# A change to a kernel

A Trainium2 kernel in Tile. Each change is traced through the code before it is run; then its result is given, and at the end why.

## The inputs

From the reference program:

~~~python
D_MODEL = 1024
BATCH = 1
SEQ = 256
DEPTH = 1
HEAD_DIM = 64
MIX_WIDTH = D_MODEL
RWKV_WIDTH = MIX_WIDTH // 2
MOBA_WIDTH = MIX_WIDTH - RWKV_WIDTH
RWKV_HEADS = RWKV_WIDTH // HEAD_DIM
MOBA_HEADS = MOBA_WIDTH // HEAD_DIM
DECAY_LORA = max(32, int(round(1.8 * D_MODEL ** 0.5 / 32)) * 32)
AAA_LORA = max(32, int(round(1.8 * D_MODEL ** 0.5 / 32)) * 32)
GATE_LORA = max(32, int(round(0.6 * D_MODEL ** 0.8 / 32)) * 32)
RWKV_LN_EPS = 64e-5
RWKV_PROJ = 3 * RWKV_WIDTH + DECAY_LORA + AAA_LORA + GATE_LORA
MOBA_PROJ = 3 * MOBA_WIDTH
IN_COLS = RWKV_PROJ + MOBA_PROJ
MOBA_BLOCK = 256
MOBA_TOPK = 3
MOBA_QUERY_CHUNK = 16
N_EXPERTS = 32
TOP_K = 4
D_FF = D_MODEL
SWIGLU_LIMIT = 7.0
SWIGLU_ALPHA = 1.702
EXPERT_ROWS = 128
NORM_EPS = 1e-6
kernel_name = 'hybrid_rwkv7_moba_moe_adaln_block'
~~~

The reference program's inputs, by name, type and shape:

~~~text
x: float32 [1, 256, 1024]
c: float32 [1, 1024]
w_ada: float32 [1, 1024, 6144]
b_ada: float32 [1, 6144]
norm1_g: float32 [1, 1024]
w_in: float32 [1, 1024, 3360]
rwkv_mu: float32 [1, 1824]
rwkv_w0: float32 [1, 512]
rwkv_w_up: float32 [1, 64, 512]
rwkv_a0: float32 [1, 512]
rwkv_a_up: float32 [1, 64, 512]
rwkv_g_up: float32 [1, 160, 512]
rwkv_k_k: float32 [1, 512]
rwkv_k_a: float32 [1, 512]
rwkv_r_k: float32 [1, 8, 64]
rwkv_ln_g: float32 [1, 512]
rwkv_ln_b: float32 [1, 512]
q_norm_g: float32 [1, 64]
k_norm_g: float32 [1, 64]
w_out: float32 [1, 1024, 1024]
norm2_g: float32 [1, 1024]
w_router: float32 [1, 1024, 32]
b_router: float32 [1, 32]
w_gate_up: float32 [1, 32, 1024, 2048]
b_gate_up: float32 [1, 32, 2048]
w_down: float32 [1, 32, 1024, 1024]
b_down: float32 [1, 32, 1024]
~~~

## The kernel

This version passes the check below. Parts that the changes do not touch are left out, as marked.

~~~python
import math
from contextlib import ExitStack
import numpy as np
import concourse.bass as bass
import concourse.tile as tile
from concourse import mybir
from concourse.bass import ds
import concourse._compat as _compat
def _warn_once_fixed(msg, *args, **kwargs):
    kwargs.pop("level", None)
_compat.warn_once_per_call_stack = _warn_once_fixed
_compat.log.warn_once_per_call_stack = _warn_once_fixed
bass.log.warn_once_per_call_stack = _warn_once_fixed
F32 = mybir.dt.float32
I32 = mybir.dt.int32
AF = mybir.ActivationFunctionType
ALU = mybir.AluOpType
AX = mybir.AxisListType
PSUM = bass.MemoryType.PSUM
D = 1024
T = 256
KC = 8
NE = 32
SL = 64
DECAY = math.exp(-0.5)
NORM_EPS = 1e-6
LN_EPS = 64e-5
_CST = {}
def _consts():
    cols = []
    def put(name, a):
        a = np.asarray(a, np.float32)
        _CST[name] = (sum(x.shape[1] for x in cols), a.shape[1])
        cols.append(a)
    p = np.arange(128)
    s = p % 64
    j = np.arange(64)
    put("ident", np.eye(128))
    put("tri", (p[:, None] < p[None, :]))
    put("iota", np.broadcast_to(j[None, :], (128, 64)))
    put("ones", np.ones((128, 1)))
    strict = (s[:, None] < j[None, :]).astype(np.float32)
    incl = (s[:, None] <= j[None, :]).astype(np.float32)
    lo = (p < 64)[:, None]
    put("mgb", np.where(lo, np.hstack([strict, incl]), np.hstack([incl, strict])))
    put("mkg", np.where(lo, np.hstack([incl, strict]), np.hstack([strict, incl])))
    for l in range(1, 6):
        b = 2 ** l
        m = (s[:, None] // (2 * b) == j[None, :] // (2 * b)) & ((s // b) % 2 == 1)[:, None] & ((j // b) % 2 == 0)[None, :]
        put(f"lev{l}", -m.astype(np.float32))
    put("lev0", -((s[:, None] % 2 == 1) & (j[None, :] == s[:, None] - 1)).astype(np.float32))
    put("id64", (s[:, None] == j[None, :]))
    k = np.arange(256)
    d2 = (k[None, :] - 128 - p[:, None]).astype(np.float32)
    d1 = (np.arange(128)[None, :] - p[:, None]).astype(np.float32)
    dd = np.hstack([d2, d1])
    put("dist", np.where(dd > 0, np.float32(-1e30), dd))
    put("reset", np.broadcast_to((k % 64 != 0)[None, :], (128, 256)))
    put("blk", (p[:, None] // 64 == p[None, :] // 64))
    put("blk2", (p[:, None] // 64 == np.arange(2)[None, :]))
    return np.ascontiguousarray(np.hstack(cols))
_CONST = _consts()
NKEEP = 128 + 128 + 64 + 1
NU = 22
_ROWS = {}
_n = 0
for _name, _r in (("c", 8), ("norm1_g", 8), ("norm2_g", 8), ("rwkv_mu", 15), ("rwkv_w0", 4), ("rwkv_a0", 4),
                  ("rwkv_k_k", 4), ("rwkv_k_a", 4), ("rwkv_r_k", 4), ("q_norm_g", 1), ("k_norm_g", 1)):
    _ROWS[_name] = (_n, _r)
    _n += _r
NROW = _n
def body(ctx, tc, cst, x, c, w_ada, b_ada, norm1_g, w_in, rwkv_mu, rwkv_w0, rwkv_w_up, rwkv_a0, rwkv_a_up, rwkv_g_up,
         rwkv_k_k, rwkv_k_a, rwkv_r_k, rwkv_ln_g, rwkv_ln_b, q_norm_g, k_norm_g, w_out, norm2_g, w_router, b_router,
         w_gate_up, b_gate_up, w_down, b_down, out, dbg=None, stop=99):
    nc = tc.nc
    mm = nc.tensor.matmul
    tr = nc.tensor.transpose
    act = nc.scalar.activation
    V = nc.vector
    G = nc.gpsimd
    cp = ctx.enter_context(tc.tile_pool(name="cp", bufs=1))
    up = ctx.enter_context(tc.tile_pool(name="up", bufs=NU))
    sm = ctx.enter_context(tc.tile_pool(name="sm", bufs=2))
    pp = ctx.enter_context(tc.tile_pool(name="pp", bufs=1, space=PSUM))
    def U(name):
        return up.tile([128, 2048], F32, name=name, tag="u")
    def S2(name, dims=None):
        t = sm.tile([128, 512], F32, name=name, tag="s2", bufs=8)
        return t
    def PA(name):
        return pp.tile([128, 2, 512], F32, name=name, tag="A", bufs=2)
    def PB(name):
        return pp.tile([128, 512], F32, name=name, tag="B", bufs=4)
    def dump(name, t):
        if dbg is not None and name in dbg:
            nc.gpsimd.dma_start(out=dbg[name], in_=t)
    def dram(ap, offset, dims):
        return bass.AP(tensor=ap.tensor, offset=ap.offset + offset, ap=dims)
    X = U("X").rearrange("p (t d) -> p t d", t=2)
    for t in range(2):
        nc.sync.dma_start(out=X[:, t, :], in_=x[0, t * 128:(t + 1) * 128, :])
    CK = cp.tile([128, NKEEP], F32, name="cst_k")
    CH = U("cst_h")
    pack = cp.tile([128, 128], F32, name="pack")
    V.memset(pack, 0.0)
    nc.scalar.dma_start(out=CK, in_=cst[:, 0:NKEEP])
    nc.scalar.dma_start(out=CH[:, 0:cst.shape[1] - NKEEP], in_=cst[:, NKEEP:])
    for name, ap in (("c", c), ("norm1_g", norm1_g), ("norm2_g", norm2_g), ("rwkv_mu", rwkv_mu), ("rwkv_w0", rwkv_w0),
                     ("rwkv_a0", rwkv_a0), ("rwkv_k_k", rwkv_k_k), ("rwkv_k_a", rwkv_k_a), ("rwkv_r_k", rwkv_r_k)):
        r0, n = _ROWS[name]
        size = int(np.prod(ap.shape))
        full = size // 128
        nc.scalar.dma_start(out=pack[r0:r0 + full, :], in_=dram(ap, 0, [[128, full], [1, 128]]))
        if size % 128:
            nc.scalar.dma_start(out=pack[r0 + full:r0 + full + 1, 0:size % 128],
                                in_=dram(ap, full * 128, [[128, 1], [1, size % 128]]))
    for name, ap in (("q_norm_g", q_norm_g), ("k_norm_g", k_norm_g)):
        nc.scalar.dma_start(out=pack[_ROWS[name][0]:_ROWS[name][0] + 1, :].rearrange("p (a b) -> p a b", a=2),
                            in_=dram(ap, 0, [[64, 1], [0, 2], [1, 64]]))
    def cc(name, lo=0, n=None):
        o, w = _CST[name]
        b = o + lo
        e = o + (w if n is None else lo + n)
        return CK[:, b:e] if o < NKEEP else CH[:, b - NKEEP:e - NKEEP]
    ident = cc("ident")
    ones = cc("ones")
    plan = []
    def q(name, fills):
        plan.append((name, fills))
    def ada(g, k):
        return lambda t: nc.sync.dma_start(out=t, in_=w_ada[0, k * 128:(k + 1) * 128, g * 2048:(g + 1) * 2048])
    for k in range(KC):
        q(("ada", 0, k), ada(0, k))
    def win(c0, w):
        def f(t):
            nc.sync.dma_start(out=t.rearrange("p (k n) -> p k n", k=KC)[:, :, 0:w],
                              in_=w_in[0, :, c0:c0 + w].rearrange("(k p) n -> p k n", p=128))
        return f
    def winm(c0, h):
        def f(t):
            nc.sync.dma_start(out=t.rearrange("p (k n) -> p k n", k=4),
                              in_=w_in[0, h * 512:(h + 1) * 512, c0:c0 + 512].rearrange("(k p) n -> p k n", p=128))
        return f
    for name, c0 in (("lo", 1536), ("k0", 512), ("k1", 768), ("r0", 0), ("r1", 256), ("v0", 1024), ("v1", 1280)):
        q(("win", name), win(c0, 256))
    for i, name in enumerate("qkv"):
        for h in range(2):
            q(("winm", name, h), winm(1824 + 512 * i, h))
    for g in (1, 2):
        for k in range(KC):
            q(("ada", g, k), ada(g, k))
    def wom(i):
        return lambda t: nc.sync.dma_start(out=t.rearrange("p (k n) -> p k n", k=2),
                                           in_=w_out[0, 512 + 256 * i:768 + 256 * i, :].rearrange("(k p) n -> p k n", p=128))
    def wor(i):
        def f(t):
            for half in range(2):
                hh = 1 - half
                nc.sync.dma_start(
                    out=t[:, half * 1024:(half + 1) * 1024],
                    in_=dram(w_out, (4 * i + hh) * 64 * D, [[128 * D, 2], [D, 64], [1, D]]))
        return f
    for i in range(2):
        q(("wo", "m", i), wom(i))
    for i in range(2):
        q(("wo", "r", i), wor(i))
    def gu(e, k):
        return lambda t: nc.sync.dma_start(out=t, in_=w_gate_up[0, e, k * 128:(k + 1) * 128, :])
    def dn(e, i):
        return lambda t: nc.sync.dma_start(out=t.rearrange("p (k n) -> p k n", k=2),
                                           in_=w_down[0, e, i * 256:(i + 1) * 256, :].rearrange("(k p) n -> p k n", p=128))
    for e in range(NE):
        for k in range(KC):
            q(("gu", e, k), gu(e, k))
        if e:
            for i in range(4):
                q(("dn", e - 1, i), dn(e - 1, i))
    for i in range(4):
        q(("dn", NE - 1, i), dn(NE - 1, i))
    S = {"next": 0, "head": 2, "peak": 2}
    W = {}
    def load_next():
        name, f = plan[S["next"]]
        t = U("w_" + "_".join(str(z) for z in name))
        f(t)
        W[name] = t
        S["next"] += 1
    def pump():
        while S["next"] < len(plan) and len(W) + max(S["head"], S["peak"]) < NU:
            load_next()
    def done(name):
        W.pop(name)
        pump()
    def need(name):
        while name not in W:
            assert len(W) + S["head"] < NU, ("no slot", name)
            load_next()
        return W[name]
    def take(name):
        S["head"] += 1
        assert len(W) + S["head"] <= NU, (name, S, list(W))
        return U(name)
    def drop(n=1, peak=None):
        S["head"] -= n
        if peak is not None:
            S["peak"] = peak
        pump()
    S["peak"] = 16
    pump()
    wm = take("wm")
# ... lines 211 to 215 left out
    nc.scalar.dma_start(out=wg[0:32, 1, :], in_=rwkv_g_up[0, 128:160, :])
    wx = wm[:, 1536:1792].rearrange("p (k n) -> p k n", k=KC)
    nc.scalar.dma_start(out=wx, in_=w_in[0, :, 1792:1824].rearrange("(k p) n -> p k n", p=128))
    lor = take("lor")
# ... lines 220 to 228 left out
    wr = cp.tile([128, KC, NE], F32, name="wr")
    nc.scalar.dma_start(out=wr, in_=w_router[0].rearrange("(k p) n -> p k n", p=128))
    br = cp.tile([128, NE], F32, name="br")
    nc.scalar.dma_start(out=br, in_=dram(b_router, 0, [[0, 128], [1, NE]]))
    bgu = cp.tile([128, 512], F32, name="bgu")
    for i in range(4):
        nc.scalar.dma_start(out=bgu[32 * i:32 * i + 32, :], in_=b_gate_up[0, :, i * 512:(i + 1) * 512])
    pk = PB("pk")
    tr(pk[:, 0:128], pack, ident)
    par = cp.tile([128, 128], F32, name="par")
    V.tensor_copy(par, pk[:, 0:128])
    def pr(name, i=0):
        return par[:, _ROWS[name][0] + i:_ROWS[name][0] + i + 1]
    def prs(name):
        r0, n = _ROWS[name]
        return par[:, r0:r0 + n]
    sc = cp.tile([128, KC], F32, name="sc")
    act(sc, prs("c"), AF.Sigmoid)
    V.tensor_tensor(out=sc, in0=sc, in1=prs("c"), op=ALU.mult)
    omu = cp.tile([128, 15], F32, name="omu")
    V.tensor_scalar(omu, prs("rwkv_mu"), -1.0, 1.0, op0=ALU.mult, op1=ALU.add)
    oka = cp.tile([128, 4], F32, name="oka")
    V.tensor_scalar(oka, prs("rwkv_k_a"), -1.0, 1.0, op0=ALU.mult, op1=ALU.add)
    qg = cp.tile([128, 1], F32, name="qg")
    V.tensor_scalar(qg, pr("q_norm_g"), 0.125, None, op0=ALU.mult)
    mhalf = cp.tile([128, 1], F32, name="mhalf")
    V.memset(mhalf, -0.5)
    def mods(g):
        a = take(f"acc{g}")
        G.memset(a, 0.0)
        nc.scalar.dma_start(out=a[0:1, :], in_=b_ada[0:1, g * 2048:(g + 1) * 2048])
        for k in range(KC):
            w = need(("ada", g, k))
            V.scalar_tensor_tensor(a, w, sc[:, k:k + 1], a, op0=ALU.mult, op1=ALU.add)
            done(("ada", g, k))
        return a
    def columns(a, lo, n, name):
        ps = PB("pcol")
        for i in range(n):
            mm(ps[:, i:i + 1], a[:, lo + i * 128:lo + (i + 1) * 128], ones, start=True, stop=True)
        r = cp.tile([128, n], F32, name=name)
        V.tensor_copy(r, ps[:, 0:n])
        return r
    def rms(t, src, dst):
        ss = sm.tile([128, 2], F32, name="rss")
        act(dst, src, AF.Square, accum_out=ss[:, 0:1])
        V.tensor_scalar(ss[:, 0:1], ss[:, 0:1], 1.0 / D, NORM_EPS, op0=ALU.mult, op1=ALU.add)
        G.tensor_tensor(out=ss[:, 1:2], in0=ss[:, 0:1], in1=mhalf, op=ALU.pow)
        V.tensor_scalar(dst, src, ss[:, 1:2], None, op0=ALU.mult)
    hT = take("hT").rearrange("p (k t) -> p k t", k=KC)
    xn = take("xn").rearrange("p (t d) -> p t d", t=2)
    for t in range(2):
# ... lines 281 to 296 left out
    A1 = cp.tile([128, KC], F32, name="A1")
# ... lines 298 to 305 left out
    def project(dst, lhs, mcol, rows=128, ps=None):
        ps = PB("pj")
        for k in range(KC):
            mm(ps[0:rows, 0:256], lhs(k), hT[:, k, :], start=(k == 0), stop=(k == KC - 1))
        sh = shifts[nsh[0] % 2]
        nsh[0] += 1
        act(sh[0:rows, 1:257], ps[0:rows, 0:256], AF.Copy, scale=pr("rwkv_mu", mcol)[0:rows])
        V.scalar_tensor_tensor(dst, ps[0:rows, 0:256], omu[0:rows, mcol:mcol + 1], sh[0:rows, 0:256], op0=ALU.mult, op1=ALU.add)
    def wv(name):
        return need(("win", name)).rearrange("p (k n) -> p k n", k=KC)
    KR = take("kr").rearrange("p (a b t) -> p a b t", a=2, b=4)
    kraw, r = KR[:, 0], KR[:, 1]
    VS = take("vs").rearrange("p (a b t) -> p a b t", a=2, b=4)
    v, sg = VS[:, 0], VS[:, 1]
    AB = take("ab").rearrange("p (a b t) -> p a b t", a=2, b=4)
# ... lines 321 to 333 left out
        ps = PA("pz")
# ... lines 335 to 344 left out
    CE = take("ce").rearrange("p (a b t) -> p a b t", a=2, b=4)
    cs, En = CE[:, 0], CE[:, 1]
    EB = take("eb").rearrange("p (a b t) -> p a b t", a=2, b=4)
# ... lines 348 to 351 left out
    lbias = cp.tile([128, 1], F32, name="lbias")
    V.memset(lbias, 8.0 * math.log(2.0))
    for i in range(2):
        ps = PB("pn")
# ... lines 356 to 358 left out
        act(o, o, AF.Ln, scale=65536.0)
    for i in range(2):
        o = rn[:, 2 * i:2 * i + 2, :]
        act(o, o, AF.Exp, scale=-0.5, bias=lbias)
# ... lines 363 to 381 left out
    BK = take("bk").rearrange("p (b c a n) -> p b c a n", a=2, b=4, c=4)
    hs = [slice(0, 64), slice(64, 128)]
    KRG = [take(f"krg{h}").rearrange("p (b c n) -> p b c n", b=4, c=4) for h in range(2)]
# ... lines 385 to 392 left out
    V.tensor_tensor(out=kp, in0=kp, in1=kraw, op=ALU.mult)
    V.tensor_tensor(out=aa, in0=aa, in1=kk, op=ALU.mult)
# ... lines 395 to 409 left out
    drk = cp.tile([128, 4, 2], F32, name="drk")
    for p in range(4):
        V.tensor_scalar(drk[:, p, :], cc("blk2"), pr("rwkv_r_k", p), None, op0=ALU.mult)
    dec = cp.tile([128, 4, 4], F32, name="dec")
# ... lines 414 to 418 left out
    bon = cp.tile([128, 4, 4], F32, name="bon")
    ps = PB("pbon")
# ... lines 421 to 428 left out
    BV = take("bv").rearrange("p (a c b n) -> p a c b n", a=2, c=4, b=4)
    bv, ysb = BV[:, 0], BV[:, 1]
    for i in range(2):
        ps = PB("pvt")
# ... lines 433 to 448 left out
    XZ = take("xz").rearrange("p (a n) -> p a n", a=2)
    Xi = XZ[:, 0, :].rearrange("p (b g c n) -> p b g c n", b=4, g=2, c=2)
    Zi = XZ[:, 1, :].rearrange("p (h b n) -> p h b n", h=2, b=8)
    YT = take("yt").rearrange("p (a n) -> p a n", a=2)
    Yi = YT[:, 0, :].rearrange("p (b g h n) -> p b g h n", b=4, g=2, h=2)
    TT = YT[:, 1, :].rearrange("p (b c n) -> p b c n", b=4, c=4)
    GB = take("gb").rearrange("p (b c n) -> p b c n", b=4, c=4)
    SB = take("sb").rearrange("p (b c h n) -> p b c h n", b=4, c=4, h=2)
    for i in range(4):
        ps = PB("pg")
# ... lines 459 to 461 left out
        V.tensor_tensor(out=GB[:, i], in0=ps.rearrange("p (c n) -> p c n", c=4), in1=cc("mgb")[:, None, :].to_broadcast([128, 4, 128]), op=ALU.mult)
    for i in range(2):
        ps = PB("pa0")
# ... lines 465 to 469 left out
        V.tensor_tensor(out=xv, in0=ps.rearrange("p (c n) -> p c n", c=8), in1=cc("lev0")[:, None, :].to_broadcast([128, 8, 64]), op=ALU.mult)
        V.tensor_tensor(out=xv, in0=xv, in1=cc("id64")[:, None, :].to_broadcast([128, 8, 64]), op=ALU.add)
    for i in range(4):
        ps = PB("pg")
# ... lines 474 to 481 left out
        ps = PB("psb")
# ... lines 483 to 486 left out
    def flip():
        for i in range(2):
            ps = PB("pyt")
            for j in range(4):
                p, g = 2 * i + j // 2, j % 2
                tr(ps[:, j * 128:(j + 1) * 128], Xi[:, p, g, :, :].rearrange("p c n -> p (c n)"), ident)
            act(Yi[:, 2 * i:2 * i + 2].rearrange("p b g h n -> p (b g h n)"), ps, AF.Copy)
# ... lines 494 to 520 left out
        ps = PB("ptt")
# ... lines 522 to 539 left out
    for c_ in range(4):
# ... lines 541 to 556 left out
        if c_ < 3:
            pst = PB("pst")
            for p in range(4):
                for hh in range(2):
                    mm(pst[hs[hh], p * 64:p * 64 + 64], SB[:, p, c_, hh, :], RS2[:, p, c_, hh, :], start=True, stop=True)
            for hh in range(2):
                pv = pst[hs[hh], 0:256].rearrange("p (b n) -> p b n", b=4)
                o = RS1[hs[hh], :, c_ + 1, hh, :]
                V.tensor_tensor(out=o, in0=pv, in1=RS1[hs[hh], :, c_, hh, :], op=ALU.add)
                V.tensor_tensor(out=o, in0=o, in1=dec[hs[hh], c_, :, None].to_broadcast([64, 4, 64]), op=ALU.mult)
        for p in range(4):
            for hh in range(2):
                mm(psw[hs[1 - hh], hh, p * 64:p * 64 + 64], GB[hs[hh], p, c_, ro[hh]:ro[hh] + 64], RS2[hs[hh], p, c_, hh, :], start=False, stop=True, skip_group_check=True)
        y = ysb[:, c_]
        act(y[64:128], psw[64:128, 0, 0:256].rearrange("p (b n) -> p b n", b=4), AF.Copy)
        V.tensor_copy(y[0:64], psw[0:64, 1, 0:256].rearrange("p (b n) -> p b n", b=4))
        st = sm.tile([128, 3, 4], F32, name="gst")
        ysq = S2("ysq")[:, 0:256].rearrange("p (b n) -> p b n", b=4)
        V.tensor_reduce(out=st[:, 0, :], in_=y, axis=AX.X, op=ALU.add)
        V.scalar_tensor_tensor(y, st[:, 0, :, None].to_broadcast([128, 4, 64]), -1.0 / 64, y, op0=ALU.mult, op1=ALU.add)
        act(ysq, y, AF.Square)
        V.tensor_reduce(out=st[:, 1, :], in_=ysq, axis=AX.X, op=ALU.add)
        V.tensor_scalar(st[:, 1, :], st[:, 1, :], 1.0 / 64, LN_EPS, op0=ALU.mult, op1=ALU.add)
        G.tensor_tensor(out=st[:, 2, :], in0=st[:, 1, :], in1=mhalf.to_broadcast([128, 4]), op=ALU.pow)
        V.tensor_tensor(out=y, in0=y, in1=st[:, 2, :, None].to_broadcast([128, 4, 64]), op=ALU.mult)
        V.tensor_tensor(out=y, in0=y, in1=lng, op=ALU.mult)
        V.tensor_tensor(out=y, in0=y, in1=bv[:, c_], op=ALU.add)
        ps = PB("pyo")
        for b_ in range(2):
            tr(ps[:, b_ * 128:(b_ + 1) * 128], y[:, 2 * b_:2 * b_ + 2, :].rearrange("p b n -> p (b n)"), ident)
        tok = slice(c_ * 64, c_ * 64 + 64)
        V.tensor_tensor(out=yT[:, :, :, tok], in0=ps[:, 0:256].rearrange("p (b h t) -> p b h t", b=2, h=2), in1=gT[:, :, :, tok], op=ALU.mult)
    dump("yT", yT)
    drop(10, peak=9)
    if stop <= 1:
        return
    QK = take("qk").rearrange("p (a t n) -> p a t n", a=2, t=2)
    MV = take("mv").rearrange("p (a t n) -> p a t n", a=2, t=2)
    vt, msq = MV[:, 0], MV[:, 1]
    QKT = take("qkt").rearrange("p (a b t) -> p a b t", a=2, b=4)
    mst = cp.tile([128, 2, 2, 8], F32, name="mst")
    for i, name in enumerate("qkv"):
        ps = [PB("pm0"), PB("pm1")]
        for k in range(KC):
            w = need(("winm", name, k // 4)).rearrange("p (k n) -> p k n", k=4)
            for t in range(2):
                mm(ps[t], hT[:, k, t * 128:(t + 1) * 128], w[:, k % 4, :], start=(k == 0), stop=(k == KC - 1))
            if k % 4 == 3:
                done(("winm", name, k // 4))
        for t in range(2):
            if i == 2:
                act(vt[:, t, :], ps[t], AF.Copy)
            else:
                act(QK[:, i, t, :], ps[t], AF.Copy)
                act(msq[:, t, :], ps[t], AF.Square)
                V.tensor_reduce(out=mst[:, t, i, :], in_=msq[:, t, :].rearrange("p (h n) -> p h n", h=8), axis=AX.X, op=ALU.add)
                V.tensor_scalar(mst[:, t, i, :], mst[:, t, i, :], 1.0 / 64, NORM_EPS, op0=ALU.mult, op1=ALU.add)
                G.tensor_tensor(out=mst[:, t, i, :], in0=mst[:, t, i, :], in1=mhalf.to_broadcast([128, 8]), op=ALU.pow)
                qv = QK[:, i, t, :].rearrange("p (h n) -> p h n", h=8)
                V.tensor_tensor(out=qv, in0=qv, in1=mst[:, t, i, :, None].to_broadcast([128, 8, 64]), op=ALU.mult)
                pt = PB("pqt")
                for p in range(4):
                    tr(pt[:, p * 128:(p + 1) * 128], QK[:, i, t, p * 128:(p + 1) * 128], ident)
                act(QKT[:, i, :, t * 128:(t + 1) * 128], pt.rearrange("p (b t) -> p b t", b=4), AF.Copy,
                    scale=(qg if i == 0 else pr("k_norm_g")))
    drop(2)
    ym = take("ym").rearrange("p (a b t) -> p a b t", a=2, b=4)[:, 0]
    for p in range(4):
        ps = PA("ps")
        for hh in range(2):
            h = hs[hh]
            mm(ps[:, hh, 0:256], QKT[h, 0, p, 128:256], QKT[h, 1, p, :], start=True, stop=True)
            mm(ps[:, hh, 256:384], QKT[h, 0, p, 0:128], QKT[h, 1, p, 0:128], start=True, stop=True)
        po = PB("po")
        for hh in range(2):
            hd = 2 * p + hh
            pb = S2("prob")
            sm_ = sm.tile([128, 6], F32, name="smx")
            V.scalar_tensor_tensor(pb[:, 0:384], cc("dist"), 2.0 ** -(hd + 1), ps[:, hh, 0:384], op0=ALU.mult, op1=ALU.add)
            for qc, sl_ in enumerate((slice(256, 384), slice(0, 256))):
                V.tensor_reduce(out=sm_[:, qc:qc + 1], in_=pb[:, sl_], axis=AX.X, op=ALU.max)
            V.tensor_scalar(sm_[:, 0:2], sm_[:, 0:2], -1.0, None, op0=ALU.mult)
            for qc, sl_ in enumerate((slice(256, 384), slice(0, 256))):
                act(pb[:, sl_], pb[:, sl_], AF.Exp, bias=sm_[:, qc:qc + 1], accum_out=sm_[:, 2 + qc:3 + qc])
            V.reciprocal(sm_[:, 4:6], sm_[:, 2:4])
            for qc, sl_ in enumerate((slice(256, 384), slice(0, 256))):
                V.tensor_scalar(pb[:, sl_], pb[:, sl_], sm_[:, 4 + qc:5 + qc], None, op0=ALU.mult)
            pt = PB("ppt")
            tr(pt[:, 0:128], pb[:, 256:384], ident)
            tr(pt[:, 128:256], pb[:, 0:128], ident)
            tr(pt[:, 256:384], pb[:, 128:256], ident)
            PT = S2("PT")
            act(PT[:, 0:384], pt[:, 0:384], AF.Copy)
            mm(po[hs[hh], 0:256], vt[:, 0, hd * 64:(hd + 1) * 64], PT[:, 0:256], start=True, stop=False, skip_group_check=True)
            mm(po[hs[hh], 128:256], vt[:, 1, hd * 64:(hd + 1) * 64], PT[:, 256:384], start=False, stop=True, skip_group_check=True)
        V.tensor_copy(ym[:, p, :], po[:, 0:256])
    dump("ym", ym)
    drop(3)
    if stop <= 2:
        return
    a1 = mods(1)
    s2 = columns(a1, 1024, 8, "s2")
    GA = take("ga").rearrange("p (a n) -> p a n", a=2)
    for n in range(2):
        ps = PB("pg1")
        mm(ps, ones.to_broadcast([128, 128]), a1[:, n * 512:(n + 1) * 512], start=True, stop=True)
        act(GA[:, 0, n * 512:(n + 1) * 512], ps, AF.Copy)
    drop(1)
    a2 = mods(2)
    c2 = columns(a2, 0, 8, "c2")
    A2 = cp.tile([128, KC], F32, name="A2")
    V.scalar_tensor_tensor(A2, c2, 1.0, prs("norm2_g"), op0=ALU.add, op1=ALU.mult)
    for n in range(2):
        ps = PB("pg1")
        mm(ps, ones.to_broadcast([128, 128]), a2[:, 1024 + n * 512:1024 + (n + 1) * 512], start=True, stop=True)
        act(GA[:, 1, n * 512:(n + 1) * 512], ps, AF.Copy)
    drop(1)
    g1, g2 = GA[:, 0], GA[:, 1]
    bd = take("bd")[0:32, 0:1024]
    nc.scalar.dma_start(out=bd, in_=b_down[0])
    g2z = cp.tile([128, 512], F32, name="g2z")
    V.tensor_copy(g2z[0:64], g2[0:64, 0:512])
    V.tensor_copy(g2z[64:128], g2[64:128, 512:1024])
    V.tensor_tensor(out=bd, in0=bd, in1=g2[0:32, :], op=ALU.mult)
    def wout(kind, t, lhs):
        for n in range(2):
            ps = PB("pwo")
            for i in range(4):
                w = need(("wo", kind, i // 2)).rearrange("p (k n) -> p k n", k=2)
                mm(ps, lhs(i, t), w[:, i % 2, n * 512:(n + 1) * 512], start=(i == 0), stop=(i == 3))
            ot = S2("ot")
            V.tensor_tensor(out=ot, in0=ps, in1=g1[:, n * 512:(n + 1) * 512], op=ALU.mult)
            xs = X[:, t, n * 512:(n + 1) * 512]
            G.tensor_tensor(out=xs, in0=xs, in1=ot, op=ALU.add)
    for t in range(2):
        wout("m", t, lambda i, t: ym[:, i, t * 128:(t + 1) * 128])
    for i in range(2):
        done(("wo", "m", i))
    for t in range(2):
        wout("r", t, lambda i, t: yT[:, i // 2, i % 2, t * 128:(t + 1) * 128])
    for i in range(2):
        done(("wo", "r", i))
    dump("x1", X)
    drop(2, peak=6)
    xn2 = take("xn2").rearrange("p (t d) -> p t d", t=2)
    h2 = take("h2").rearrange("p (k t) -> p k t", k=KC)
    for t in range(2):
        rms(t, X[:, t, :], xn2[:, t, :])
        for h in range(2):
            ps = PB("pxt2")
            for i in range(4):
                k = h * 4 + i
                tr(ps[:, i * 128:(i + 1) * 128], xn2[:, t, k * 128:(k + 1) * 128], ident)
            for i in range(4):
                k = h * 4 + i
                o = h2[:, k, t * 128:(t + 1) * 128]
                if i % 2:
                    act(o, ps[:, i * 128:(i + 1) * 128], AF.Identity, scale=A2[:, k:k + 1], bias=s2[:, k:k + 1])
                else:
                    V.tensor_scalar(o, ps[:, i * 128:(i + 1) * 128], A2[:, k:k + 1], s2[:, k:k + 1], op0=ALU.mult, op1=ALU.add)
    rt = cp.tile([128, 2, 6, NE], F32, name="rt")
    lg, msk, tmp, wt_, rk = (rt[:, :, i, :] for i in range(5))
    rs_ = cp.tile([128, 2, 16], F32, name="rs_")
    for t in range(2):
        ps = PB("plg")
        for k in range(KC):
            mm(ps[:, 0:NE], h2[:, k, t * 128:(t + 1) * 128], wr[:, k, :], start=(k == 0), stop=(k == KC - 1))
        V.tensor_tensor(out=lg[:, t, :], in0=ps[:, 0:NE], in1=br, op=ALU.add)
        v8 = rs_[:, t, 0:8]
        V.max(out=v8, in_=lg[:, t, :])
        V.tensor_scalar(msk[:, t, :], lg[:, t, :], v8[:, 3:4], None, op0=ALU.is_gt)
        V.tensor_reduce(out=rs_[:, t, 8:9], in_=msk[:, t, :], axis=AX.X, op=ALU.add)
        V.tensor_scalar(rs_[:, t, 9:10], rs_[:, t, 8:9], -1.0, 4.5, op0=ALU.mult, op1=ALU.add)
        V.tensor_scalar(tmp[:, t, :], lg[:, t, :], v8[:, 3:4], None, op0=ALU.is_equal)
        V.tensor_tensor_scan(wt_[:, t, :], ones.to_broadcast([128, NE]), tmp[:, t, :], 0.0, op0=ALU.mult, op1=ALU.add)
        V.tensor_scalar(wt_[:, t, :], wt_[:, t, :], rs_[:, t, 9:10], None, op0=ALU.is_lt)
        V.tensor_tensor(out=tmp[:, t, :], in0=tmp[:, t, :], in1=wt_[:, t, :], op=ALU.mult)
        V.tensor_tensor(out=msk[:, t, :], in0=msk[:, t, :], in1=tmp[:, t, :], op=ALU.add)
        V.tensor_scalar(rs_[:, t, 10:11], v8[:, 0:1], -1.0, None, op0=ALU.mult)
        act(wt_[:, t, :], lg[:, t, :], AF.Exp, bias=rs_[:, t, 10:11])
        V.scalar_tensor_tensor(wt_[:, t, :], wt_[:, t, :], 1.0, msk[:, t, :], op0=ALU.mult, op1=ALU.mult, accum_out=rs_[:, t, 11:12])
        V.reciprocal(rs_[:, t, 12:13], rs_[:, t, 11:12])
        V.tensor_scalar(wt_[:, t, :], wt_[:, t, :], rs_[:, t, 12:13], None, op0=ALU.mult)
        ps = PB("prk")
        if t:
            mm(ps[:, 0:NE], ones.to_broadcast([128, 128]), msk[:, 0, :], start=True, stop=False)
        mm(ps[:, 0:NE], cc("tri"), msk[:, t, :], start=(t == 0), stop=True)
        V.tensor_scalar(rk[:, t, :], ps[:, 0:NE], 1000.0, None, op0=ALU.add)
        V.tensor_tensor(out=rk[:, t, :], in0=rk[:, t, :], in1=msk[:, t, :], op=ALU.mult)
        V.tensor_scalar(rk[:, t, :], rk[:, t, :], -1000.0, None, op0=ALU.add)
        ps = PB("pwt")
        tr(ps[0:NE, 0:128], wt_[:, t, :], ident)
        wT = S2("wT")[0:NE, 0:128]
        V.tensor_copy(wT, ps[0:NE, 0:128])
        for n in range(2):
            ps = PB("pbd")
            mm(ps, wT, bd[:, n * 512:(n + 1) * 512], start=True, stop=True)
            xs = X[:, t, n * 512:(n + 1) * 512]
            V.tensor_tensor(out=xs, in0=ps, in1=xs, op=ALU.add)
    dump("lg", lg)
    dump("wt", wt_)
    dump("rk", rk)
    drop(3, peak=4)
    def gather(es, off, xg_):
        n = len(es)
        oh = S2("oh").rearrange("p (t n) -> p t n", t=2)
        for t in range(2):
            for i, e in enumerate(es):
                V.tensor_scalar(oh[:, t, i * SL:(i + 1) * SL], cc("iota"), float(off), rk[:, t, e:e + 1], op0=ALU.add, op1=ALU.is_equal)
        for k in range(KC):
            ps = PB("pga")
            for t in range(2):
                mm(ps[:, 0:n * SL], xn2[:, t, k * 128:(k + 1) * 128], oh[:, t, 0:n * SL], start=(t == 0), stop=(t == 1))
            if k % 2:
                act(xg_[:, k, 0:n * SL], ps[:, 0:n * SL], AF.Identity, scale=A2[:, k:k + 1], bias=s2[:, k:k + 1])
            else:
                V.tensor_scalar(xg_[:, k, 0:n * SL], ps[:, 0:n * SL], A2[:, k:k + 1], s2[:, k:k + 1], op0=ALU.mult, op1=ALU.add)
    def spread(e, off, ct):
        ps = PB("pct")
        for t in range(2):
            ow = S2("ow")[:, 0:2 * SL].rearrange("p (a n) -> p a n", a=2)
            V.tensor_scalar(ow, cc("iota")[:, None, :].to_broadcast([128, 2, SL]), float(off), rk[:, t, e:e + 1], op0=ALU.add, op1=ALU.is_equal)
            V.tensor_scalar(ow, ow, wt_[:, t, e:e + 1], None, op0=ALU.mult)
            tr(ps[:, t * 128:(t + 1) * 128], ow.rearrange("p a n -> p (a n)"), ident)
        V.tensor_copy(ct, ps[:, 0:256])
    def gate_up(e, xl):
        ps = PA("pgu")
        for a in range(2):
            for h in range(2):
                o = (2 * a + h) * 32 + e
                mm(ps[hs[h], a, :], ident[:, o:o + 1].to_broadcast([128, SL]), bgu, start=True, stop=False, skip_group_check=True)
        for k in range(KC):
            w = need(("gu", e, k))
            for a in range(2):
                for h in range(2):
                    mm(ps[hs[h], a, :], xl(k), w[:, a * 1024 + h * 512:a * 1024 + (h + 1) * 512], start=False, stop=(k == KC - 1), skip_group_check=True)
            done(("gu", e, k))
        gt = S2("gt")
        ut = S2("ut")
        V.tensor_scalar(gt, ps[:, 0, :], 7.0, None, op0=ALU.min)
        V.tensor_scalar(ut, ps[:, 1, :], 7.0, -7.0, op0=ALU.min, op1=ALU.max)
        act(gt, gt, AF.Silu, scale=1.702)
        V.scalar_tensor_tensor(ut, ut, 1.0, gt, op0=ALU.add, op1=ALU.mult)
        return ut
    def down(e, ut):
        pt = PB("pat")
        for f in range(4):
            tr(pt[:, f * 128:(f + 1) * 128], ut[:, f * 128:(f + 1) * 128], ident)
        at = S2("at").rearrange("p (f h s) -> p f h s", f=4, h=2)
        act(at.rearrange("p f h s -> p (f h s)"), pt, AF.Copy, scale=1.0 / 1.702)
        pz = PB("pzd")
        for j in range(KC):
            w = need(("dn", e, j // 2)).rearrange("p (k n) -> p k n", k=2)
            for h in range(2):
                mm(pz[hs[h], :], at[:, j % 4, j // 4, :], w[:, j % 2, h * 512:(h + 1) * 512], start=(j == 0), stop=(j == KC - 1), skip_group_check=True)
            if j % 2:
                done(("dn", e, j // 2))
        z = S2("z")
        V.tensor_tensor(out=z, in0=pz, in1=g2z, op=ALU.mult)
        return z
    def combine(pairs, last=False):
        for t in range(2):
            ps = PA("pcb")
            for i, (ct, z) in enumerate(pairs):
                for h in range(2):
                    mm(ps[:, h, :], ct[hs[h], t * 128:(t + 1) * 128], z[hs[h], :], start=(i == 0), stop=(i == len(pairs) - 1))
            for h in range(2):
                xs = X[:, t, h * 512:(h + 1) * 512]
                V.tensor_tensor(out=xs, in0=ps[:, h, :], in1=xs, op=ALU.add)
                if last:
                    nc.sync.dma_start(out=out[0, t * 128:(t + 1) * 128, h * 512:(h + 1) * 512], in_=xs)
    groups = [[0], [1, 2, 3]] + [list(range(i, i + 4)) for i in range(4, NE, 4)]
    XG = {}
    def prep(g):
        t = take("xg").rearrange("p (k n) -> p k n", k=KC)
        gather(groups[g], 0, t)
        for i, e in enumerate(groups[g]):
            XG[e] = (t, i)
    prep(0)
    todo = []
    pend = None
    for e in range(NE):
        t, i = XG[e]
        ut = gate_up(e, lambda k: t[:, k, i * SL:(i + 1) * SL])
        g = [j for j, x_ in enumerate(groups) if e in x_][0]
        if e == groups[g][-1]:
            drop(1)
        if e == groups[g][0] and g + 1 < len(groups):
            prep(g + 1)
        if pend is not None:
            todo.append((pend[0], pend[1], down(pend[0], pend[2])))
        ct = sm.tile([128, 256], F32, name="ct", bufs=4)
        spread(e, 0, ct)
        if len(todo) == 2:
            combine([(a, b) for _, a, b in todo])
            todo = []
        pend = (e, ct, ut)
    todo.append((pend[0], pend[1], down(pend[0], pend[2])))
    combine([(a, b) for _, a, b in todo], last=True)
_NAMES = ['x', 'c', 'w_ada', 'b_ada', 'norm1_g', 'w_in', 'rwkv_mu', 'rwkv_w0', 'rwkv_w_up', 'rwkv_a0', 'rwkv_a_up',
          'rwkv_g_up', 'rwkv_k_k', 'rwkv_k_a', 'rwkv_r_k', 'rwkv_ln_g', 'rwkv_ln_b', 'q_norm_g', 'k_norm_g', 'w_out',
          'norm2_g', 'w_router', 'b_router', 'w_gate_up', 'b_gate_up', 'w_down', 'b_down']
def kernel(**inputs):
    import concourse.bacc as bacc
    from concourse.bass_utils import run_bass_kernel_spmd
    nc = bacc.Bacc("TRN2", target_bir_lowering=False, num_devices=1)
    arrays = {"in_cst": _CONST}
    for name in _NAMES:
        arrays["in_" + name] = np.ascontiguousarray(inputs[name])
    args = {k[3:]: nc.dram_tensor(k, a.shape, mybir.dt.from_np(a.dtype), kind="ExternalInput").ap() for k, a in arrays.items()}
    out = nc.dram_tensor("out_0", (1, T, D), F32, kind="ExternalOutput").ap()
    with tile.TileContext(nc) as tc, ExitStack() as ctx:
        body(ctx, tc, out=out, **args)
    r = run_bass_kernel_spmd(nc, [arrays], core_ids=[0])
    return r.results[0]["out_0"]
~~~

## The check

Each version is built for the chip and then run in the instruction-level simulator with its race detector on. The run must end, and the outputs must be finite and agree with the reference within bounds. A version can fail by a data race, a semaphore race, a deadlock, NaN or inf, wrong values, a read of memory that it has not written, or a refusal by the build. The simulator fills memory that was never written with NaN and refuses most reads of bytes that still belong to an earlier tile. Tile gives a tile its slot at its first write; tiles of one tag take their slots in the order in which the code first writes them, while other ready work may be reordered; a deadlock over slots is found when the kernel is built. The race detector takes semaphore waits and drains, with what follows from them, as order. Queue order serves between TensorE's matmuls and transposes, except in the row-tile case below; on another engine it does not order a compute instruction's write after an earlier compute instruction's read, whatever the distance. It also counts as data races, when nothing orders them, two engines on one PSUM bank and 32-partition quadrant, reads included; two matmuls from different row tiles of one tiling mode into one bank and quadrant; and two Pool instructions in which different Q7 cores both read or both write the same 16 partitions, the cores being counted from each operand's start partition. A wait on an engine's compute instruction covers its earlier compute instructions. Most reads of SBUF or PSUM bytes last written under another tensor's name are refused, padding included.

## Change 1, to the kernel above

~~~diff
--- before.py
+++ after.py
@@ -37,6 +37,7 @@
     j = np.arange(64)
     put("ident", np.eye(128))
     put("tri", (p[:, None] < p[None, :]))
+    put("pidx", p[:, None])
     put("iota", np.broadcast_to(j[None, :], (128, 64)))
     put("ones", np.ones((128, 1)))
     strict = (s[:, None] < j[None, :]).astype(np.float32)
@@ -60,8 +61,9 @@
     put("blk2", (p[:, None] // 64 == np.arange(2)[None, :]))
     return np.ascontiguousarray(np.hstack(cols))
 _CONST = _consts()
-NKEEP = 128 + 128 + 64 + 1
-NU = 22
+NKEEP = 128 + 128 + 64 + 1 + 1
+NU = 21
+OVER = 4
 _ROWS = {}
 _n = 0
 for _name, _r in (("c", 8), ("norm1_g", 8), ("norm2_g", 8), ("rwkv_mu", 15), ("rwkv_w0", 4), ("rwkv_a0", 4),
@@ -82,6 +84,7 @@
     up = ctx.enter_context(tc.tile_pool(name="up", bufs=NU))
     sm = ctx.enter_context(tc.tile_pool(name="sm", bufs=2))
     pp = ctx.enter_context(tc.tile_pool(name="pp", bufs=1, space=PSUM))
+    ctx.enter_context(tc.manual_schedule())
     def U(name):
         return up.tile([128, 2048], F32, name=name, tag="u")
     def S2(name, dims=None):
@@ -753,44 +756,55 @@
             mm(ps, wT, bd[:, n * 512:(n + 1) * 512], start=True, stop=True)
             xs = X[:, t, n * 512:(n + 1) * 512]
             V.tensor_tensor(out=xs, in0=ps, in1=xs, op=ALU.add)
+    flg = cp.tile([128, 1], I32, name="flg")
+    ps = PB("pcn")
+    for t in range(2):
+        mm(ps[:, 0:NE], ones.to_broadcast([128, 128]), msk[:, t, :], start=(t == 0), stop=(t == 1))
+    V.tensor_reduce(out=rs_[:, 0, 13:14], in_=ps[:, 0:NE], axis=AX.X, op=ALU.max)
+    V.tensor_scalar(rs_[:, 0, 14:15], rs_[:, 0, 13:14], SL + 0.5, None, op0=ALU.is_gt)
+    V.tensor_copy(flg, rs_[:, 0, 14:15])
     dump("lg", lg)
     dump("wt", wt_)
     dump("rk", rk)
-    drop(3, peak=4)
-    def gather(es, off, xg_):
-        n = len(es)
+    drop(3, peak=8)
+    def onehot(o, rank, off):
+        if off:
+            V.tensor_scalar(o, cc("iota"), float(off), rank, op0=ALU.add, op1=ALU.is_equal)
+        else:
+            V.tensor_scalar(o, cc("iota"), rank, None, op0=ALU.is_equal)
+    def gather(ranks, off, xg_, S2=S2, PB=PB):
+        n = len(ranks) * SL
         oh = S2("oh").rearrange("p (t n) -> p t n", t=2)
         for t in range(2):
-            for i, e in enumerate(es):
-                V.tensor_scalar(oh[:, t, i * SL:(i + 1) * SL], cc("iota"), float(off), rk[:, t, e:e + 1], op0=ALU.add, op1=ALU.is_equal)
+            for i, rank in enumerate(ranks):
+                onehot(oh[:, t, i * SL:(i + 1) * SL], rank[t], off)
         for k in range(KC):
             ps = PB("pga")
             for t in range(2):
-                mm(ps[:, 0:n * SL], xn2[:, t, k * 128:(k + 1) * 128], oh[:, t, 0:n * SL], start=(t == 0), stop=(t == 1))
+                mm(ps[:, 0:n], xn2[:, t, k * 128:(k + 1) * 128], oh[:, t, 0:n], start=(t == 0), stop=(t == 1))
             if k % 2:
-                act(xg_[:, k, 0:n * SL], ps[:, 0:n * SL], AF.Identity, scale=A2[:, k:k + 1], bias=s2[:, k:k + 1])
+                act(xg_[:, k, 0:n], ps[:, 0:n], AF.Identity, scale=A2[:, k:k + 1], bias=s2[:, k:k + 1])
             else:
-                V.tensor_scalar(xg_[:, k, 0:n * SL], ps[:, 0:n * SL], A2[:, k:k + 1], s2[:, k:k + 1], op0=ALU.mult, op1=ALU.add)
-    def spread(e, off, ct):
+                V.tensor_scalar(xg_[:, k, 0:n], ps[:, 0:n], A2[:, k:k + 1], s2[:, k:k + 1], op0=ALU.mult, op1=ALU.add)
+    def spread(rank, weight, off, ct, S2=S2, PB=PB):
         ps = PB("pct")
         for t in range(2):
-            ow = S2("ow")[:, 0:2 * SL].rearrange("p (a n) -> p a n", a=2)
-            V.tensor_scalar(ow, cc("iota")[:, None, :].to_broadcast([128, 2, SL]), float(off), rk[:, t, e:e + 1], op0=ALU.add, op1=ALU.is_equal)
-            V.tensor_scalar(ow, ow, wt_[:, t, e:e + 1], None, op0=ALU.mult)
-            tr(ps[:, t * 128:(t + 1) * 128], ow.rearrange("p a n -> p (a n)"), ident)
+            ow = S2("ow")
+            onehot(ow[:, 0:SL], rank[t], off)
+            V.tensor_scalar(ow[:, 128:256].rearrange("p (a n) -> p a n", a=2), ow[:, None, 0:SL].to_broadcast([128, 2, SL]), weight[t], None, op0=ALU.mult)
+            tr(ps[:, t * 128:(t + 1) * 128], ow[:, 128:256], ident)
         V.tensor_copy(ct, ps[:, 0:256])
-    def gate_up(e, xl):
+    def gate_up(sel, xl, wk, free, S2=S2, PA=PA):
         ps = PA("pgu")
         for a in range(2):
             for h in range(2):
-                o = (2 * a + h) * 32 + e
-                mm(ps[hs[h], a, :], ident[:, o:o + 1].to_broadcast([128, SL]), bgu, start=True, stop=False, skip_group_check=True)
+                mm(ps[hs[h], a, :], sel(2 * a + h), bgu, start=True, stop=False, skip_group_check=True)
         for k in range(KC):
-            w = need(("gu", e, k))
+            w = wk(k)
             for a in range(2):
                 for h in range(2):
                     mm(ps[hs[h], a, :], xl(k), w[:, a * 1024 + h * 512:a * 1024 + (h + 1) * 512], start=False, stop=(k == KC - 1), skip_group_check=True)
-            done(("gu", e, k))
+            free(k)
         gt = S2("gt")
         ut = S2("ut")
         V.tensor_scalar(gt, ps[:, 0, :], 7.0, None, op0=ALU.min)
@@ -798,7 +812,7 @@
         act(gt, gt, AF.Silu, scale=1.702)
         V.scalar_tensor_tensor(ut, ut, 1.0, gt, op0=ALU.add, op1=ALU.mult)
         return ut
-    def down(e, ut):
+    def down(ut, wk, free, S2=S2, PB=PB):
         pt = PB("pat")
         for f in range(4):
             tr(pt[:, f * 128:(f + 1) * 128], ut[:, f * 128:(f + 1) * 128], ident)
@@ -806,15 +820,14 @@
         act(at.rearrange("p f h s -> p (f h s)"), pt, AF.Copy, scale=1.0 / 1.702)
         pz = PB("pzd")
         for j in range(KC):
-            w = need(("dn", e, j // 2)).rearrange("p (k n) -> p k n", k=2)
+            w = wk(j)
             for h in range(2):
-                mm(pz[hs[h], :], at[:, j % 4, j // 4, :], w[:, j % 2, h * 512:(h + 1) * 512], start=(j == 0), stop=(j == KC - 1), skip_group_check=True)
-            if j % 2:
-                done(("dn", e, j // 2))
+                mm(pz[hs[h], :], at[:, j % 4, j // 4, :], w[:, h * 512:(h + 1) * 512], start=(j == 0), stop=(j == KC - 1), skip_group_check=True)
+            free(j)
         z = S2("z")
         V.tensor_tensor(out=z, in0=pz, in1=g2z, op=ALU.mult)
         return z
-    def combine(pairs, last=False):
+    def combine(pairs, last=False, PA=PA):
         for t in range(2):
             ps = PA("pcb")
             for i, (ct, z) in enumerate(pairs):
@@ -825,34 +838,92 @@
                 V.tensor_tensor(out=xs, in0=ps[:, h, :], in1=xs, op=ALU.add)
                 if last:
                     nc.sync.dma_start(out=out[0, t * 128:(t + 1) * 128, h * 512:(h + 1) * 512], in_=xs)
+    def overflow():
+        xg_ = take("ovx").rearrange("p (k n) -> p k n", k=KC)
+        wt2 = [take("ovw0"), take("ovw1")]
+        scr = take("ovs")
+        ov = scr[:, 1536:1584]
+        ct = scr[:, 1792:2048]
+        at_ = {"oh": 1024, "ow": 1280, "gt": 0, "at": 0, "ut": 512, "z": 512}
+        def o2(name):
+            return scr[:, at_[name]:at_[name] + (512 if at_[name] < 1024 else 256)]
+        pa, pb = PA("ova"), PB("ovb")
+        env = {"S2": o2, "PB": lambda name: pb}
+        bs = scr[:, 1600:1604]
+        junk = scr[:, 1664:1728]
+        flag = nc.values_load(flg[0:1, 0:1], min_val=0, max_val=1)
+        with tc.If(flag > 0):
+            cnt = ov[:, 0:1]
+            V.memset(cnt, 0.0)
+            with tc.For_i(0, NE, 1) as e:
+                rank = [ov[:, 1 + t:2 + t] for t in range(2)]
+                weight = [ov[:, 3 + t:4 + t] for t in range(2)]
+                eq = ov[:, 8:40]
+                V.tensor_scalar(eq, cc("iota")[:, 0:NE], cnt, None, op0=ALU.is_equal)
+                for t in range(2):
+                    V.scalar_tensor_tensor(junk[:, 0:NE], rk[:, t, :], 1.0, eq, op0=ALU.mult, op1=ALU.mult, accum_out=rank[t])
+                    V.scalar_tensor_tensor(junk[:, NE:2 * NE], wt_[:, t, :], 1.0, eq, op0=ALU.mult, op1=ALU.mult, accum_out=weight[t])
+                for i in range(4):
+                    V.tensor_scalar(ov[:, 40:41], cnt, float(32 * i), None, op0=ALU.add)
+                    V.tensor_scalar(bs[:, i:i + 1], cc("pidx"), ov[:, 40:41], None, op0=ALU.is_equal)
+                for off in range(SL, T, SL):
+                    gather([rank], off, xg_, **env)
+                    spread(rank, weight, off, ct, **env)
+                    def wk(k):
+                        w = wt2[k % 2]
+                        nc.sync.dma_start(out=w, in_=w_gate_up[0, ds(e, 1), k * 128:(k + 1) * 128, :].rearrange("a p n -> (a p) n"))
+                        return w
+                    def wd(j):
+                        w = wt2[(j // 2) % 2].rearrange("p (k n) -> p k n", k=2)
+                        if j % 2 == 0:
+                            nc.sync.dma_start(out=w, in_=w_down[0, ds(e, 1), j * 128:(j + 2) * 128, :].rearrange("a (k p) n -> p (a k) n", p=128))
+                        return w[:, j % 2]
+                    ut = gate_up(lambda i: bs[:, i:i + 1].to_broadcast([128, SL]), lambda k: xg_[:, k, 0:SL], wk, lambda k: None,
+                                 S2=o2, PA=lambda name: pa)
+                    combine([(ct, down(ut, wd, lambda j: None, **env))], PA=lambda name: pa)
+                V.tensor_scalar(cnt, cnt, 1.0, None, op0=ALU.add)
+        drop(4, peak=4)
     groups = [[0], [1, 2, 3]] + [list(range(i, i + 4)) for i in range(4, NE, 4)]
     XG = {}
+    def ranks(e):
+        return [rk[:, t, e:e + 1] for t in range(2)]
     def prep(g):
         t = take("xg").rearrange("p (k n) -> p k n", k=KC)
-        gather(groups[g], 0, t)
+        gather([ranks(e) for e in groups[g]], 0, t)
         for i, e in enumerate(groups[g]):
-            XG[e] = (t, i)
+            XG[e] = (t, i, g)
+    def run_down(e, ct, ut):
+        def wd(j):
+            return need(("dn", e, j // 2)).rearrange("p (k n) -> p k n", k=2)[:, j % 2]
+        def free(j):
+            if j % 2:
+                done(("dn", e, j // 2))
+        return ct, down(ut, wd, free)
     prep(0)
     todo = []
     pend = None
     for e in range(NE):
-        t, i = XG[e]
-        ut = gate_up(e, lambda k: t[:, k, i * SL:(i + 1) * SL])
-        g = [j for j, x_ in enumerate(groups) if e in x_][0]
+        t, i, g = XG[e]
+        def sel(b):
+            o = b * 32 + e
+            return ident[:, o:o + 1].to_broadcast([128, SL])
+        ut = gate_up(sel, lambda k: t[:, k, i * SL:(i + 1) * SL], lambda k: need(("gu", e, k)), lambda k: done(("gu", e, k)))
         if e == groups[g][-1]:
             drop(1)
         if e == groups[g][0] and g + 1 < len(groups):
             prep(g + 1)
         if pend is not None:
-            todo.append((pend[0], pend[1], down(pend[0], pend[2])))
+            todo.append(run_down(*pend))
         ct = sm.tile([128, 256], F32, name="ct", bufs=4)
-        spread(e, 0, ct)
+        spread(ranks(e), [wt_[:, t_, e:e + 1] for t_ in range(2)], 0, ct)
         if len(todo) == 2:
-            combine([(a, b) for _, a, b in todo])
+            combine(todo)
             todo = []
         pend = (e, ct, ut)
-    todo.append((pend[0], pend[1], down(pend[0], pend[2])))
-    combine([(a, b) for _, a, b in todo], last=True)
+        if e == OVER:
+            overflow()
+    todo.append(run_down(*pend))
+    combine(todo, last=True)
 _NAMES = ['x', 'c', 'w_ada', 'b_ada', 'norm1_g', 'w_in', 'rwkv_mu', 'rwkv_w0', 'rwkv_w_up', 'rwkv_a0', 'rwkv_a_up',
           'rwkv_g_up', 'rwkv_k_k', 'rwkv_k_a', 'rwkv_r_k', 'rwkv_ln_g', 'rwkv_ln_b', 'q_norm_g', 'k_norm_g', 'w_out',
           'norm2_g', 'w_router', 'b_router', 'w_gate_up', 'b_gate_up', 'w_down', 'b_down']
~~~

### Trace

1. The hunks in order.
- Constants: `pidx` [128,1] enters after `tri`; `NKEEP` 322; `NU` 22 to 21; `OVER = 4`.
- `tc.manual_schedule()` is entered.
- New `flg` (I32), PSUM tile `pcn` (tag B), `rs_` columns 13 and 14; `drop(3, peak=8)`.
- `onehot` is new; `gather`, `spread`, `gate_up`, `down`, `combine` take callbacks; `spread` now uses `ow[:, 0:64]` and `ow[:, 128:256]`.
- `overflow()`: four tiles of tag "u", `pa` (tag A), `pb` (tag B), all created before `tc.If`, written inside `If` and `For_i`.
- The expert loop calls `overflow()` after e = 4.

2. Constants. Offsets: `ident` 0, `tri` 128, `pidx` 256, `iota` 257, `ones` 321, `mgb` 322. `o < NKEEP` sends the first five to `CK` and `mgb` to `CH[:, 0:]`. The split matches 322.

3. Do the asserts in `take` and `need` hold at NU = 21? `pump` loads while `len(W) + max(head, peak) < NU`. At peak 16, W fills to 5 (before: 6), so `len(W) + head <= NU` holds for any head up to the peak, as before. A `need` beyond the prefetch could matter in the projection lines, which are left out. In `project` the head is far below 16.

4. Head count at the router. Working back from the passing code: `drop(2, peak=6)`, then `xn2` and `h2` taken. Live: X, ga, bd, `xn2` and `h2`. From `drop(10, peak=9)`: qk, mv, qkt taken (+3), drop 2, ym +1, drop 3, acc1, ga, drop, acc2, drop, bd: net +2, drop 2, +2, drop 3. Net from H0: H0+3-2+1-3+2+2-2-3+... = H0-2 after counting acc1+ga-1 = +1, acc2-1 = 0, bd +1, -2, +2, -3: H0-1+2-2+2-3 = H0-2. The old peak 4 with X, `xn2` and up to two `xg` fits head 2, so H0 = 4 (X, CH, hT, yT's tile). During the loop head is 2 plus `xg` tiles.

5. The peak at `overflow()`. prep(0): head 3. e=0: drop, prep(1): 3. e=1: prep(2): 4. e=3: drop: 3. e=4: prep(3): 4. Four takes give 8, equal to `peak=8`. W at `drop(3, peak=8)`: earlier peak 6, head up to 5 or 6, W up to 15. Raising the peak stops loads until W falls under 13, so by e = 4 W is at most 13, and 13 + 8 = 21. The assert holds and the tag has exactly enough slots.

6. Is `CH` still read after it was counted free? `cc("iota")`, `cc("pidx")`, `ident`, `ones` all lie in `CK`, per step 2. Closed.

7. The flag. `pcn` sums `msk` over both token halves with start on t=0. All 128 partitions receive the per-expert counts. `rs_[:, 0, 13:15]` lies inside 16 columns and is written before it is read. `flg` is written by `V.tensor_copy` before `values_load`. The mean load is 256·4/32 = 32 tokens per expert. The passing kernel handles only ranks 0 to 63, so on these inputs no expert with real weight exceeds 64. The flag is 0 and the `If` body does not run. Runtime faults inside the body are therefore not met; only the build sees it.

8. Main path `spread`. `onehot` writes `ow[:, 0:64]`; the next op reads it broadcast twice and writes 128:256; `tr` reads 128:256. All read bytes are written. With off 0, `iota == rank` with a pointer scalar gives the same mask as `(iota + 0) == rank`. `gather` reads `oh[:, t, 0:n]`, which the loop over `ranks` fills. `run_down` returns `(ct, z)`; `need(...)[:, j % 2]` equals the old slice.

9. Body shapes at build. `o2("oh")` is 256 wide, viewed [2,128], used 0:64. `ow` is 1280:1536. `gt`/`at` share 0:512 and `ut`/`z` share 512:1024 inside one tile, so tracked dependencies order them: `at` follows the transposes of `ut`, `z` follows the matmuls. `ov` 1536:1584 (index 40 fits), `bs` 1600:1604, `junk` 1664:1728, `ct` 1792:2048 do not overlap. `wd` at j=6 reads rows 768:1024, in range. `pb` serves as `pt` then `pz`; `at` is copied out between. `combine` puts row tiles h=0,1 into banks `ps[:, h, :]`, separate banks.

10. Can `pa` and `pb` get slots? Tag A has 2, tag B has 4. Before the `If`, every `pgu`, `pcb`, `pct`, `pzd` has its readers traced earlier than the block, so all are released. Slots are free.

11. Can the four "u" tiles get slots inside the block? First writes occur in the `If`, which is scheduled as a unit. Before it, the live tiles are X, `xn2`, two `xg` and 13 weights: 17. The remaining four slots belong to tiles whose readers are all traced before the block (dn 3). No release depends on work after the block, so no cycle over slots forms.

12. Tags carried across the block. At e=4: todo history: e=1 one pair, e=2 combine, e=3 one, e=4 combine. So only `pend = (4, ct, ut)` crosses; `ut` holds one of 8 "s2" slots and `ct` one of 4. The body allocates from neither tag.

13. After the block. `drop(4, peak=4)` pumps four more weights into slots that the overflow tiles release. Those releases depend on accessors inside a skipped branch. How Tile balances semaphores for a branch not taken, and whether a tile created outside and first written inside a nested loop is accepted, the Trainium skill does not say. No printed line contradicts it. The new owners are filled whole by DMA before reading.

14. `manual_schedule`. Taken as program order per engine, the SP queue's weight loads wait for a slot. Each load after those of the first `pump()` follows a `done` or `drop` in trace order, so the freed tile's readers precede it. Output DMAs come last. Whether every `drop` in the left-out lines follows the last read is not printed. One printed place: `drop(3, ...)` frees ga, bd, h2, all read earlier; `drop(1)` after `mods(1)` follows the reads of `a1`. For "s2": `ut` of e lives through gather `oh`, `at`, `z`, two `ow`, next `gt`, `ut`, then `down`; about 8 allocations, and the slots come from a free pool with `z` pending at most two. No stall shows.

15. Space. One 8 KiB slot goes, a few bytes come. No overflow.

16. Weighing. No printed line leads to a failure. The residual risks are a build refusal of the control-flow or scheduling constructs, then a slot deadlock under fixed order with the tag exactly full. The riskiest new access is the four takes at 21 of 21 slots, closed by `drop(3, peak=8)`. The forecast is a pass, with moderate confidence.

Verdict before the run: it passes the check (chance of passing: 57 in 100).

### Result

The version passed the check.

## Why change 1 passed

A near version deadlocked:

~~~text
DeadlockException: Deadlock detected!
Tile junk_2828 (needed by I-2813, BassTileConditionalBlock from kernel.py::846) is waiting for a slot of tag 's2' of pool 'sm' (bufs=8); only 1 of that tag's slots is held (by ut_2688), but this control-flow block can't start until as many are free as its body uses.
If the tiles on a line above must be live at the same time, raise bufs= for their tag or give some of them another tag.
  line 931, in kernel: with tile.TileContext(nc) as tc, ExitStack() as ctx:
~~~

From that version to this one (the hunks that bear on the fault; 2 others are left out):

~~~diff
--- before.py
+++ after.py
@@ -772,5 +773,5 @@
         else:
             V.tensor_scalar(o, cc("iota"), rank, None, op0=ALU.is_equal)
-    def gather(ranks, off, xg_):
+    def gather(ranks, off, xg_, S2=S2, PB=PB):
         n = len(ranks) * SL
         oh = S2("oh").rearrange("p (t n) -> p t n", t=2)
@@ -786,5 +787,5 @@
             else:
                 V.tensor_scalar(xg_[:, k, 0:n], ps[:, 0:n], A2[:, k:k + 1], s2[:, k:k + 1], op0=ALU.mult, op1=ALU.add)
-    def spread(rank, weight, off, ct):
+    def spread(rank, weight, off, ct, S2=S2, PB=PB):
         ps = PB("pct")
         for t in range(2):
@@ -794,5 +795,5 @@
             tr(ps[:, t * 128:(t + 1) * 128], ow[:, 128:256], ident)
         V.tensor_copy(ct, ps[:, 0:256])
-    def gate_up(sel, xl, wk, free):
+    def gate_up(sel, xl, wk, free, S2=S2, PA=PA):
         ps = PA("pgu")
         for a in range(2):
@@ -812,5 +813,5 @@
         V.scalar_tensor_tensor(ut, ut, 1.0, gt, op0=ALU.add, op1=ALU.mult)
         return ut
-    def down(ut, wk, free):
+    def down(ut, wk, free, S2=S2, PB=PB):
         pt = PB("pat")
         for f in range(4):
@@ -827,5 +828,5 @@
         V.tensor_tensor(out=z, in0=pz, in1=g2z, op=ALU.mult)
         return z
-    def combine(pairs, last=False):
+    def combine(pairs, last=False, PA=PA):
         for t in range(2):
             ps = PA("pcb")
@@ -841,6 +842,14 @@
         xg_ = take("ovx").rearrange("p (k n) -> p k n", k=KC)
         wt2 = [take("ovw0"), take("ovw1")]
-        ov = cp.tile([128, 48], F32, name="ov")
-        ct = cp.tile([128, 256], F32, name="ovct")
+        scr = take("ovs")
+        ov = scr[:, 1536:1584]
+        ct = scr[:, 1792:2048]
+        at_ = {"oh": 1024, "ow": 1280, "gt": 0, "at": 0, "ut": 512, "z": 512}
+        def o2(name):
+            return scr[:, at_[name]:at_[name] + (512 if at_[name] < 1024 else 256)]
+        pa, pb = PA("ova"), PB("ovb")
+        env = {"S2": o2, "PB": lambda name: pb}
+        bs = scr[:, 1600:1604]
+        junk = scr[:, 1664:1728]
         flag = nc.values_load(flg[0:1, 0:1], min_val=0, max_val=1)
         with tc.If(flag > 0):
@@ -853,14 +862,12 @@
                 V.tensor_scalar(eq, cc("iota")[:, 0:NE], cnt, None, op0=ALU.is_equal)
                 for t in range(2):
-                    junk = S2("junk")
                     V.scalar_tensor_tensor(junk[:, 0:NE], rk[:, t, :], 1.0, eq, op0=ALU.mult, op1=ALU.mult, accum_out=rank[t])
                     V.scalar_tensor_tensor(junk[:, NE:2 * NE], wt_[:, t, :], 1.0, eq, op0=ALU.mult, op1=ALU.mult, accum_out=weight[t])
-                bs = S2("bs").rearrange("p (i n) -> p i n", i=4)
                 for i in range(4):
                     V.tensor_scalar(ov[:, 40:41], cnt, float(32 * i), None, op0=ALU.add)
-                    V.tensor_scalar(bs[:, i, 0:1], cc("pidx"), ov[:, 40:41], None, op0=ALU.is_equal)
+                    V.tensor_scalar(bs[:, i:i + 1], cc("pidx"), ov[:, 40:41], None, op0=ALU.is_equal)
                 for off in range(SL, T, SL):
-                    gather([rank], off, xg_)
-                    spread(rank, weight, off, ct)
+                    gather([rank], off, xg_, **env)
+                    spread(rank, weight, off, ct, **env)
                     def wk(k):
                         w = wt2[k % 2]
@@ -872,8 +879,9 @@
                             nc.sync.dma_start(out=w, in_=w_down[0, ds(e, 1), j * 128:(j + 2) * 128, :].rearrange("a (k p) n -> p (a k) n", p=128))
                         return w[:, j % 2]
-                    ut = gate_up(lambda i: bs[:, i, 0:1].to_broadcast([128, SL]), lambda k: xg_[:, k, 0:SL], wk, lambda k: None)
-                    combine([(ct, down(ut, wd, lambda j: None))])
+                    ut = gate_up(lambda i: bs[:, i:i + 1].to_broadcast([128, SL]), lambda k: xg_[:, k, 0:SL], wk, lambda k: None,
+                                 S2=o2, PA=lambda name: pa)
+                    combine([(ct, down(ut, wd, lambda j: None, **env))], PA=lambda name: pa)
                 V.tensor_scalar(cnt, cnt, 1.0, None, op0=ALU.add)
-        drop(3, peak=4)
+        drop(4, peak=4)
     groups = [[0], [1, 2, 3]] + [list(range(i, i + 4)) for i in range(4, NE, 4)]
     XG = {}
~~~

The exposed place is the new `tc.If(flag > 0)` block. The rule comes from the near version's message, and the Trainium skill does not state it: as the message puts it, "this control-flow block can't start until as many are free as its body uses", here of the slots of tag 's2'.

When `overflow()` is called at `e == OVER`, `pend = (e, ct, ut)` is still waiting for `run_down`, which comes after the block. That `ut` holds one of the 8 slots of tag 's2' across the block, matching "held (by ut_2688)".

The near version created 's2' tiles inside the body: 2 `junk`, 1 `bs`, and 7 on each of 3 `off` trips (`oh`, two `ow`, `gt`, `ut`, `at`, `z`), 24 in all. With one slot held only 7 can be free, and by the message that is fewer than the body uses, so `junk_2828` waits for ever.

This version creates no tile in the body. `scr = take("ovs")` supplies `junk`, `bs`, `ov`, `ct` and, through `o2`, every `S2` request; `pa, pb = PA("ova"), PB("ovb")` do the same for PSUM. In the kernel before the change, the same `S2(...)` lines stood outside any control-flow block and took slots one at a time.

The body likely never executed, since the flag is likely 0 on these inputs, so its values and ordering count as not run.

On a chip. No chip run of this version is shown, and a pass in the simulator leaves that open.

The trace in hindsight. Step 12 decided it: only `pend` crosses the block, and the body allocates from neither tag.

Step 16 ranked the "u" count (13 + 8 = 21) as riskiest; the near version's message points at 's2'.

The result settles step 13's doubts for the build and simulator, and step 14's doubt about `manual_schedule` and the unprinted `drop` calls.

Step 3's "far below 16" and step 4's H0 = 4 rested on left-out lines. Step 14 guessed what `manual_schedule` does. Step 7 inferred the flag of 0; no message shows it.

To carry over. When a change adds a `tc.If` or `tc.For_i` block, list each tag of which the body first writes tiles, those created before the block included, and check that no tile of that tag held across the block, with its reader after it, leaves fewer free slots than the body uses.
